# A change to a kernel

A Trainium2 kernel in raw Bass. Each change is traced through the code before it is run; then its result is given, and at the end why.

## The inputs

From the reference program:

~~~python
D_MODEL = 1024
BATCH = 1
SEQ = 512
DEPTH = 1
CHUNK = 64
Q_BLOCK = 128
CONV_DIM = D_MODEL // 2
CONV_WIDTH = 3
N_HEADS = 8
NOPE_DIM = 64
ROPE_DIM = 32
V_DIM = 64
Q_LORA = 384
KV_LORA = 256
ROPE_THETA = 10000.0
D_FF = 2816
PLE_DIM = 256
EPS = 1e-6
QK_DIM = NOPE_DIM + ROPE_DIM
SPLIT_SIZES = (CONV_DIM, CONV_DIM, CONV_DIM, Q_LORA, KV_LORA, ROPE_DIM, D_MODEL, D_MODEL)
N_IN = CONV_DIM * 3 + Q_LORA + KV_LORA + ROPE_DIM + 2 * D_MODEL
DEPTH_2 = 2
N_MIXERS = 3
EXPAND = 2
D_INNER = EXPAND * D_MODEL
GLA_HEADS = 4
GLA_DK = D_MODEL // GLA_HEADS
GLA_DV = D_INNER // GLA_HEADS
GLA_RANK = 16
GLA_GATE_NORM = 16.0
GLA_CHUNK = 64
DSA_HEADS = 16
DSA_HEAD_DIM = D_INNER // DSA_HEADS
IDX_HEADS = 8
IDX_DIM = 64
TOPK_MAX = 256
ATTN_SCALE = DSA_HEAD_DIM ** -0.5
INDEX_SCALE = (IDX_HEADS ** -0.5) * (IDX_DIM ** -0.5)
CONV_WIDTH_2 = 31
ROPE_THETA_2 = 500000.0
DSA_ROT_DIM = DSA_HEAD_DIM // 4
IDX_ROT_DIM = IDX_DIM // 4
ALPHA = (2 * DEPTH_2) ** 0.25
NORM_EPS = 1e-5
def setup_inputs(seed=0):
    out = dict(first_inputs(seed))
    for name, value in second_inputs(seed + 1).items():
        if name != "x":
            out[name + "_2"] = value
    return out
def setup_inputs(seed=0):
    import zlib
    import numpy as np
    out = dict(_drawn_inputs(seed))
    spreads = {}
    factors = {'g_q_lat': 8.0,
     'g_kv_lat': 7.359,
     'b_ffn_conv': 7.149,
     'gla_b_a_2': 7.194,
     'gla_gn_g_2': 8.0}
    for name, (base, spread) in spreads.items():
        noise = np.random.default_rng([zlib.crc32(name.encode()), seed]).standard_normal(out[name].shape)
        drawn = base * np.exp(spread * noise) if base else spread * noise
        out[name] = __import__('jax').numpy.asarray(drawn.astype(out[name].dtype))
    for name, factor in factors.items():
        out[name] = (out[name] * factor).astype(out[name].dtype)
    return out
~~~

## The kernel

This version passes the check below. Parts that the changes do not touch are left out, as marked.

~~~python
import numpy as np
from contextlib import ExitStack
import concourse.bass as bass
from concourse import mybir
F32 = mybir.dt.float32
F32R = mybir.dt.float32r
I32 = mybir.dt.int32
U32 = mybir.dt.uint32
ACT = mybir.ActivationFunctionType
ALU = mybir.AluOpType
P = 128
T = 512
QT = T // P
D = 1024
KD = D // P
# ... lines 16 to 20 left out
JF = DFF // P
# ... lines 22 to 27 left out
GH, GDK, GDV, GRANK = 4, 256, 512, 16
# ... lines 29 to 33 left out
DSA_SCALE = DHD ** -0.5
INDEX_SCALE = (IH ** -0.5) * (ID ** -0.5)
ALPHA = 4 ** 0.25
# ... lines 37 to 42 stand in the diff
          ("gla_a", 6), ("gla", 16 * GH - 4), ("ln1", 2), ("ple2", KD),
          ("idx", 7), ("dsa", 3 * DH),
          ("ln2", 2), ("ple3", KD)]
U0 = {}
_n = 0
for _name, _count in STAGES:
    U0[_name] = _n
# ... lines 50 to 52 left out
RAW = 4
SLOTS = 2
# ... lines 55 to 62 left out
def attn_unit(name):
    return U0["attn"] + ATTN_UNITS.index(name)
# ... lines 65 to 139 left out
    def __init__(self, sem, names, n=1):
        self.sem, self.names, self.n = sem, names, n
        self.per = len(names)
        self.credit = max(self.per, 1)
        self.total = self.credit + n * self.per
        self.next = 0
    def at(self, name, i=0):
        return i * self.per + (self.credit + self.names.index(name) + 1)
    def done(self, ins, name):
        assert self.names[self.next] == name, (self.names[self.next], name)
        self.next = (self.next + 1) % self.per
        ins.then_inc(self.sem, 1)
# ... lines 152 to 156 left out
def build(nc, ins, out):
    ctx = ExitStack()
    with ctx:
        def sb(name, shape, dt):
            return ctx.enter_context(nc.sbuf_tensor(name, shape, dt))
        def sem(name):
            return ctx.enter_context(nc.semaphore(name))
        raw = sb("raw", [P, RAW, 8 * P], F32)
        w_hi = sb("w_hi", [P, SLOTS, 8, P], F32R)
        w_lo = sb("w_lo", [P, SLOTS, 8, P], F32R)
        op_hi = sb("op_hi", [P, KD, T], F32R)
        op_lo = sb("op_lo", [P, KD, T], F32R)
        h = sb("h", [P, KD, T], F32)[:, :, :]
        area = nc.alloc_sbuf_tensor_at("area", [P, 2 * KD * T], F32R, offset=nc.sbuf_base)
        eb = sb("eb", [P, 2 * KD, T], F32)
# ... lines 172 to 178 stand in the diff
        row_parts = sb("row_parts", [P, 2 * QT], F32R)[:, :]
        row_mask = sb("row_mask", [P, 2 * QT], F32)[:, 0:QT]
        ones_r = nc.alloc_sbuf_tensor_at("ones_r", [P, P], F32R, offset=nc.sbuf_base + 4 * C0["tri"])[:, :]
        cst = sb("cst", [P, CONSTS], F32)
        gain = sb("gain", [P, GAINS], F32)
        st = sb("st", [P, 64], F32)
        ps = [ctx.enter_context(nc.psum_tensor(f"bank{b}", [P, T], F32)) for b in range(8)]
# ... lines 186 to 188 left out
        def gcol(name, i):
            return gain[:, bass.ds(G0[name] + i, 1)]
        ident, ones = const("ident"), const("ones")[:, 0:P]
        rs, acc, sq = fx[:, 0, :], fx[:, 1, :], fx[:, 2, :]
        total_hi, total_lo = total[:, 2 * T:3 * T], total[:, 0:T]
        row_home = {"lat": total[:, T:2 * T], "res1": total[:, 0:T], "ln2": total[:, 0:T]}
        def pair(at, n, x=r2):
# ... lines 196 to 202 left out
        ob_hi, ob_lo = pair(0, 4)
# ... lines 204 to 209 left out
        ya_hi, ya_lo = pair(8, 4)
        mix_hi, mix_lo = pair(16, 8)
        f_hi, f_lo = pair(0, HJ)
        p_hi, p_lo = pair(24, 2)
# ... lines 214 to 219 stand in the diff
        gv_hi, gv_lo = pair(8, 4)
        at_hi, at_lo = pair(16, 3)
        ga_hi, ga_lo = pair(22, 5)
        x2_hi, x2_lo = pair(0, 8)
        def oz_hi(n):
            return op_hi[:, n] if n < KD else x2_hi[:, n - KD]
        def oz_lo(n):
            return op_lo[:, n] if n < KD else x2_lo[:, n - KD]
# ... lines 228 to 292 left out
        landed = [sem(f"landed{r}") for r in range(RAW)]
        hi_ready = sem("hi_ready")
        half_hi, half_ready = sem("half_hi"), sem("half_ready")
        split_ready = sem("split_ready")
        unit_done = sem("unit_done")
# ... lines 298 to 305 left out
        v_in = [sem(f"v_in{k}") for k in range(2)]
        wi_in = sem("wi_in")
        turned_hi = sem("turned_hi")
# ... lines 309 to 314 stand in the diff
            S[name] = {"act": Steps(sem(f"act_{name}"), act, n), "dve": Steps(sem(f"dve_{name}"), dve, n),
                       "pe": Steps(sem(f"pe_{name}"), pe, n)}
        M8 = range(KD)
        stage("start", 1,
              [f"{a}{m}" for m in M8 for a in ("hi", "sq")] + ["sumh", "sqrt", "sin", "abs"],
              [f"{a}{m}" for m in M8 for a in ("lo", "acc") if (a, m) != ("acc", 0)]
              + ["pos", "suml", "ang0", "turn", "whole", "red1", "red2", "red3", "clip", "rs"],
              ["sum"])
        LB = range(5)
        stage("lat", 1,
              [f"sq{b}" for b in LB[:4]] + ["sqrt_q", "sq4", "hi0", "hi1", "sqrt_kv", "hi2", "turned", "hi3", "hi4", "cos"],
              ["z0", "z1", "z2", "acc1", "acc2", "z3", "quarter", "sin0", "mask", "rs_q", "high_q", "low_q", "rows_q", "z4", "n0", "n1", "acc4", "lo1", "n2", "lo0",
# ... lines 327 to 329 left out
        V4 = range(QT)
        stage("attn", 1,
              ["qf_0", "k0h", "k1h", "kh_0", "kh_1", "qh_0"] + [f"vh{t}" for t in V4] + sum([attn_act(p) for p in range(NH // 2)], []),
# ... lines 333 to 341 stand in the diff
              + [x for m in range(0, KD, 2) for x in ([f"hi{m}", f"hi{m + 1}"] if m else []) + [f"{a}{m + n}" for n in range(2) for a in ("k", "sq")]]
              + ["sqrt2", "row2"],
              ["rs"] + [x for m in range(0, KD, 2) for x in [f"{a}{m + n}" for n in range(2) for a in ("sc", "h")]
                        + [f"lo{m}", f"lo{m + 1}"] + [f"w{n}" for n in (m - 2, m - 1) if n > 0]] + [f"w{KD - 2}", f"w{KD - 1}", "rs2", "high2", "low2", "rows2"],
              ["e0", "sum", "e1", "root", "e2", "sum2", "turn2", "row2"])
        for half in (0, 1):
            stage(f"up{half}", HJ, ["g0", "ge", "v0", "hi"],
# ... lines 349 to 435 left out
        def ple_stage(name, t):
            first = ["g0", "g1", "hi0", "g2", "hi1", "t0", "g3", "hi2", "t1", "hi3", "t2", "t3"]
            late = [x for m in range(4, KD) for x in (f"g{m}", f"hi{m}", f"t{m}")]
# ... lines 439 to 452 left out
        for g, (n, first, end, tiles) in enumerate(index_groups()):
# ... lines 454 to 466 left out
            dsa_act += [f"oh_{x}" for x in dsa_late(n - DH + 2)]
        stage("dsa", 1, dsa_act,
              sum([dsa_slot(DSA_DVE, n) + [f"ol_{x}" for x in dsa_late(n - DH + 3)] for n in range(-3, DH)], []),
# ... lines 470 to 476 stand in the diff
        def ln_column(n):
            return st[:, 32 + 4 * n:36 + 4 * n]
        def row_column(bank):
# ... lines 480 to 492 left out
        def enter(eng, who, name, others=("act", "dve", "pe"), after=None):
            k = ORDER.index(name)
            if k:
                before = S[after or ORDER[k - 1]][who]
                eng.wait_ge(before.sem, before.total)
            mine = S[name][who]
            eng.sem_inc(mine.sem, mine.credit)
            for other in others:
                if other != who:
# ... lines 502 to 507 stand in the diff
                sp.dma_start(raw[:, r, :], ins["weights"][bass.ds(u, 1)].rearrange("a p n -> (a p) n")).then_inc(landed[r], 16)
            def load_attn(name, r):
                if name[0] == "c":
                    load_from(U0["attn"] + int(name[1:]) + NH, r)
                    return
                if name[0] == "h":
                    n = int(name[1:])
                    blocks = raw[:, r, 0:5 * P].rearrange("p (k n) -> p k n", n=P)
                    def columns(at, head, first, width, some, done):
                        source = ins["weights"][U0["attn"] + head, :, 0:5 * P].rearrange("p (k n) -> p k n", n=P)
                        sp.dma_start(blocks[:, some, at:at + width], source[:, some, first:first + width]).then_inc(done, 16)
# ... lines 519 to 532 left out
                for b in range(2):
                    o = (3 + int(name[1])) * P + b * VD
                    sp.dma_start(raw[:, r, 0:T].rearrange("p (a b n) -> p b a n", b=2, n=VD)[:, b], heads[:, b, :, o:o + VD]).then_inc(v_in[int(name[1])], 16)
            def load_dsa(u, name, r):
# ... lines 537 to 542 left out
                else:
# ... lines 544 to 546 left out
                    sp.dma_start(raw[:, r, :].rearrange("p (a n) -> p a n", a=2),
                                 ins["weights"][first:first + 2, :, o:o + 4 * P].rearrange("a p n -> p a n")).then_inc(landed[r], 16)
            def load_from(u, r):
                sp.dma_start(raw[:, r, :], ins["weights"][u]).then_inc(landed[r], 16)
            def load_rank(u, r):
                sp.dma_start(raw[0:32, r, :], ins["weights"][u, 0:32]).then_inc(landed[r], 16)
                for g in range(1, QT):
                    sp.dma_start(raw[32 * g:32 * g + 32, r, :], ins["weights"][u, 0:32]).then_inc(rank_in, 16)
            def load_index_keys(r):
                keys, weights = U0["idx"] + 3, U0["idx"] + 6
                blocks = raw[:, r, :].rearrange("p (k n) -> p k n", n=P)
                sp.dma_start(blocks[:, :, ID:ID + IH], ins["weights"][weights].rearrange("p (k n) -> p k n", n=P)[:, :, 0:IH]).then_inc(wi_in, 16)
                sp.wait_ge(wi_in, 16)
                sp.dma_start(blocks[:, :, 0:ID], ins["weights"][keys].rearrange("p (k n) -> p k n", n=P)[:, :, 0:ID]).then_inc(landed[r], 16)
# ... lines 561 to 564 left out
            sp.dma_start(raw[:, 0, 0:4 * P], ins["weights"][0, :, 0:4 * P]).then_inc(first_in, 16)
            sp.dma_start(h[:, 0], ins["x"][0]).then_inc(x_first, 16)
            sp.dma_start(raw[:, 0, 4 * P:8 * P], ins["weights"][0, :, 4 * P:8 * P]).then_inc(landed[0], 16)
# ... lines 568 to 573 left out
            early, late = C0["mla_bias"], C0["inv_freq"]
            sp.dma_start(cst[:, 0:early], ins["consts"][:, 0:early]).then_inc(cst_in, 16)
            sp.dma_start(cst[:, late:], ins["consts"][:, late:]).then_inc(cst_in, 16)
# ... lines 577 to 580 left out
            sp.dma_start(cst[:, early:late], ins["consts"][:, early:late]).then_inc(cst_rest, 16)
# ... lines 582 to 648 left out
            for who in ("act", "dve", "pe"):
                sp.wait_ge(end[who].sem, end[who].total)
            sp.wait_ge(out_sem, 16 * KD)
        @block.gpsimd
        def _(pool):
            values = [attn_unit("V0"), attn_unit("V1")]
            pairs = [attn_unit(f"h{n}") for n in range(0, NH, 2)]
            queries = [attn_unit(f"h{n}") for n in range(1, NH, 4)]
            def missing(u):
                return sum(x % RAW == u % RAW and u > x for x in values)
            halves = [*range(HALVED), *sorted(attn_unit(f"c{n}") for n in range(3 * JC)), U0["gla_a"]]
            def split_half(u, r):
# ... lines 661 to 663 left out
                pool.sem_inc(pool_held, 1)
                def part(at, end, hi_done, ready, count):
                    hi, lo = [w[:, s].rearrange("p k n -> p (k n)")[:, at:end] for w in (w_hi, w_lo)]
                    pool.tensor_scalar(hi, raw[:, r, at:end], 1.0, 0.0, ALU.mult, ALU.add).then_inc(hi_done, 1)
                    pool.wait_ge(hi_done, count)
                    pool.tensor_tensor(lo, raw[:, r, at:end], hi.bitcast(F32), ALU.subtract).then_inc(ready, 1)
# ... lines 670 to 674 left out
            def split(u, r, free, w=8 * P, at=0, done=None):
                s = r % SLOTS
                if free:
                    pool.wait_ge(unit_done, done or u - (SLOTS - 1))
                hi = w_hi[:, s].rearrange("p k n -> p (k n)")[:, at:w]
                lo = w_lo[:, s].rearrange("p k n -> p (k n)")[:, at:w]
                pool.sem_inc(pool_held, 1)
                pool.tensor_scalar(hi, raw[:, r, at:w], 1.0, 0.0, ALU.mult, ALU.add).then_inc(hi_ready, 1)
                pool.wait_ge(hi_ready, u + 1)
                pool.tensor_tensor(lo, raw[:, r, at:w], hi.bitcast(F32), ALU.subtract).then_inc(split_ready, 1)
            def split_turned_keys(u, r):
# ... lines 686 to 689 left out
                hi, both = [w[:, s].rearrange("p k n -> p (k n)") for w in (w_hi, w_lo)]
                pool.sem_inc(pool_held, 1)
                pool.tensor_scalar(hi, raw[:, r, :], 1.0, 0.0, ALU.mult, ALU.add).then_inc(hi_ready, 1)
                pool.tensor_scalar(of(both, 0), of(raw[:, r, :], 0), 1.0, 0.0, ALU.mult, ALU.add).then_inc(turned_hi, 1)
                pool.wait_ge(hi_ready, u + 1)
                pool.tensor_tensor(of(both, 1), of(raw[:, r, :], 0), of(hi.bitcast(F32), 0), ALU.subtract).then_inc(split_ready, 1)
            def split_rank_down(u, r):
                x = raw[:, r, :].rearrange("p (k n) -> p k n", n=P)[:, :, 0:32]
                hi, lo = rank_down[:, :, 0:32], rank_down[:, :, 32:64]
                pool.sem_inc(pool_held, 1)
                pool.tensor_scalar(hi, x, 1.0, 0.0, ALU.mult, ALU.add).then_inc(hi_ready, 1)
                pool.wait_ge(hi_ready, u + 1)
                pool.tensor_tensor(lo, x, hi.bitcast(F32), ALU.subtract).then_inc(split_ready, 1)
            def split_rank_up(u, r):
                pool.wait_ge(rank_in, 16 * (QT - 1))
                pool.sem_inc(pool_held, 1)
                pool.tensor_scalar(rank_up, raw[:, r, :], 1.0, 0.0, ALU.mult, ALU.add).then_inc(hi_ready, 1)
                pool.wait_ge(hi_ready, u + 1)
                rows = slice(32, 64)
                pool.tensor_tensor(rank_up[rows], raw[rows, r, :], rank_up[rows].bitcast(F32), ALU.subtract).then_inc(split_ready, 1)
                pool.wait_ge(split_ready, u + 1)
            first, rounds = -(-U0["mix"] // RAW), LOADS // RAW
            rank_round = gla_low_unit // RAW
            for u in range(first * RAW):
                r = u % RAW
                if u in values:
                    pool.wait_ge(v_in[values.index(u)], 32)
                    split(u, r, True, T)
                else:
# ... lines 719 to 721 left out
                    pool.wait_ge(landed[r], 16 * (u // RAW + 1 - missing(u)))
# ... lines 723 to 728 left out
                    if u == U0["lat"] + 5:
                        split_turned_keys(u, r)
                        continue
                    split(u, r, u >= SLOTS, 5 * P if u in pairs else 3 * P if u in queries else 8 * P, 4 * P if u in halves else 0)
            def split_rounds(some):
                with pool.Fori(*some) as k:
# ... lines 735 to 741 stand in the diff
                    pool.wait_ge(S["ple1"]["dve"].sem, S["ple1"]["dve"].at("sqb"))
                    split_half(u, u % RAW)
                    split(u, u % RAW, False, at=4 * P)
# ... lines 745 to 747 left out
                elif u == gla_up_unit:
# ... lines 749 to 756 left out
            for u in range(ln1_round * RAW, ln1_end * RAW):
                pool.wait_ge(landed[u % RAW], 16 * (u // RAW + 1 - missing(u)))
                split(u, u % RAW, True, at=4 * P if u == U0["ln1"] else 2 * P if u == U0["ln1"] + 1 else 0)
            split_rounds((ln1_end, rounds))
            for u in range(rounds * RAW, LOADS):
                pool.wait_ge(landed[u % RAW], 16 * (u // RAW + 1 - missing(u)))
                split(u, u % RAW, True)
        @block.tensor
        def _(pe):
            def split_mm(o, ah, al, bh, bl, start, stop, skip=False):
                pe.matmul(o, ah, bh, start=start, stop=False, skip_group_check=skip)
                pe.matmul(o, ah, bl, start=False, stop=False, skip_group_check=skip)
                return pe.matmul(o, al, bh, start=False, stop=stop, skip_group_check=skip)
            def blocks(o, s, kbs, xh, xl, stop=True, start=True):
                for n, (kb, k) in enumerate(kbs):
                    mm = split_mm(o, w_hi[:, s, kb], w_lo[:, s, kb], xh[:, k], xl[:, k],
                                  start and n == 0, stop and n == len(kbs) - 1)
                return mm
            def unit(u, parity, bank, xh=op_hi, xl=op_lo):
                pe.wait_ge(split_ready, u + 1)
                blocks(ps[bank][:, :], parity, [(k, k) for k in range(8)], xh, xl).then_inc(unit_done, 1)
# ... lines 778 to 788 left out
            def row(out, column, start=True):
# ... lines 790 to 797 left out
            def first_block():
                pe.wait_ge(half_hi, 1)
                pe.wait_ge(a.sem, a.at("hi0"))
                for m in range(4):
                    pe.matmul(ps[m][:, :], w_hi[:, 0, m], op_hi[:, 0], start=True, stop=False)
                pe.wait_ge(d.sem, d.at("lo0"))
# ... lines 804 to 828 left out
            z.done(pe.matmul(ps[4][:, :], still_tile, total_lo, start=False, stop=True), "sum")
# ... lines 830 to 848 left out
            z.done(row_spread(ps[7][:, :], "lat", still_tile), "root_q")
# ... lines 850 to 854 left out
            pe.wait_ge(d.sem, d.at("lo1"))
# ... lines 856 to 944 left out
            z.done(row_spread(ps[4][:, :], "lat", still_tile), "root_kv")
# ... lines 946 to 962 left out
            for p in range(NH // 2):
# ... lines 964 to 1005 left out
                mla_turn(3, y)
                mla_turn(2, y)
                conv_unit(c + 2, 5, 8)
# ... lines 1009 to 1041 stand in the diff
            pe.wait_ge(split_ready, u + 1)
# ... lines 1043 to 1049 stand in the diff
                u = U0["wo"] + m
                pe.wait_ge(split_ready, u + 1)
                if m >= 3:
                    pe.wait_ge(a.sem, a.at(f"sq{m - 3}"))
                unit(u, u % 2, m % 3, mix_hi, mix_lo)
            def ple_part(name, m, bank, xh, xl, parts=range(2)):
                z, u = S[name]["pe"], U0[name]
# ... lines 1057 to 1065 left out
            pe.wait_ge(split_ready, U0["res1"] + 1)
# ... lines 1067 to 1073 left out
            pe.wait_ge(d.sem, d.at("rs"))
# ... lines 1075 to 1107 left out
            blocks(ps[4][:, :], u % 2, [(KD - 1, KD - 1)], op_hi, op_lo, start=False).then_inc(unit_done, 1)
# ... lines 1109 to 1136 left out
                pe.wait_ge(up_d.sem, up_d.at("lo", HJ - 2))
# ... lines 1138 to 1153 left out
                                        pe.wait_ge(up_d.sem, up_d.at("lo", HJ - 1))
# ... lines 1155 to 1171 left out
                                    pe.wait_ge(up_d.sem, up_d.at("lo", HJ - 1))
# ... lines 1173 to 1208 left out
            pe.wait_ge(d.sem, d.at("rs"))
# ... lines 1210 to 1228 left out
            for half, x in enumerate(("sqa", "sqb")):
                pe.wait_ge(ple_d.sem, ple_d.at(x))
                total = column_sum(4, fx[:, 11, :], False, True, range(2 * half, 2 * half + 2))
            z.done(total, "sum")
            z.done(early_part(0, (1,)), "q0")
            pe.wait_ge(d.sem, d.at("rs"))
# ... lines 1235 to 1348 left out
            def gla_project(p, first=0, end=KD):
                oh, ol = gla_gated_out(p)
                name = "" if p == GH - 1 else f"_{p}"
                stage = S["ln1" if p == GH - 1 else "gla"]
# ... lines 1353 to 1431 left out
                pe.wait_ge(d.sem, d.at("rs"))
# ... lines 1433 to 1435 left out
            def ln_blockwise(u0, name):
                a, d = S[name]["act"], S[name]["dve"]
                n = len(ln_tiles(name))
                late = [(n - 2) % 3, (n - 1) % 3]
# ... lines 1440 to 1510 left out
            before_a, before = S["ple2"]["act"], S["ple2"]["dve"]
            a, d, z = enter(pe, "pe", "idx", ())
            u = U0["idx"]
            pe.wait_ge(before_a.sem, before_a.at("t1"))
# ... lines 1515 to 1687 left out
        def _(act):
            def hi(steps, name, o, i_):
                steps.done(act.activation(o, i_, ACT.Copy), name)
# ... lines 1691 to 1724 left out
            act.wait_ge(z.sem, z.at("sum"))
# ... lines 1726 to 1816 left out
            act.wait_ge(unit_done, attn_unit("V1") + 1)
            for t in range(QT):
                hi(a, f"vh{t}", av_hi[:, t], by_head(ps[3 + t][:, :]))
            for p in range(NH // 2):
# ... lines 1821 to 1861 left out
                mla_key_high(x + 2)
                mla_key_high(y + 2)
                mla_turned_high(3, y)
# ... lines 1865 to 1880 stand in the diff
            load_roots()
            def wo_out(m):
                a.done(act.activation(fbuf[:, m], ps[m % 3][:, :], ACT.Copy), f"f{m}")
# ... lines 1884 to 1887 left out
            for m in range(KD - 1):
                act.wait_ge(unit_done, U0["wo"] + m + 1)
                wo_out(m)
                wo_square(m)
            act.wait_ge(unit_done, U0["wo"] + KD)
# ... lines 1893 to 1905 left out
            act.wait_ge(z.sem, z.at("sum"))
# ... lines 1907 to 1923 left out
            for half in (0, 1):
                name = f"up{half}"
                a, d, z = enter(act, "act", name)
                def ffn_block(i, banks):
                    for n, x in enumerate("gv"):
# ... lines 1929 to 1932 left out
                        a.done(act.activation(fx[:, 5 + n, :], ps[banks + n][:, :], ACT.Identity, bias=gcol("b_ffn_conv", blk),
                                              scale=gcol("conv_ffn_w", blk + 4 * JF)), f"{x}0")
                        if n == 0:
                            act.wait_ge(d.sem, d.at("g2", i))
# ... lines 1937 to 1978 left out
                act.wait_ge(z.sem, z.at("sum"))
# ... lines 1980 to 2371 left out
        def _(dve):
            def lo(steps, name, o, src, high):
                steps.done(dve.tensor_tensor(o, src, high.bitcast(F32), ALU.subtract), name)
            def mul(steps, name, o, x, y):
                steps.done(dve.tensor_tensor(o, x, y, ALU.mult), name)
            def add(steps, name, o, x, y):
                steps.done(dve.tensor_tensor(o, x, y, ALU.add), name)
            def stt(steps, name, o, x, s, y, op0, op1):
                steps.done(dve.scalar_tensor_tensor(out=o, in0=x, scalar=s, in1=y, op0=op0, op1=op1), name)
            def sync(steps, name, i=0):
                dve.wait_ge(steps.sem, steps.at(name, i))
            def at(tile, i):
                return tile[:, bass.ds(i, 1), :].rearrange("p a t -> p (a t)")
# ... lines 2385 to 2477 left out
            lat = fx[:, 3:8, :]
# ... lines 2479 to 2484 left out
            def low_part(b):
                sync(a, f"hi{b}")
                o_hi, o_lo = (qn_hi[:, b], qn_lo[:, b]) if b < 3 else (kvn_hi[:, b - 3], kvn_lo[:, b - 3])
# ... lines 2488 to 2615 left out
            def conv_scaled(step, j):
# ... lines 2617 to 2619 left out
                dve.wait_ge(unit_done, attn_unit(f"c{n}") + 1)
# ... lines 2621 to 2643 left out
            for p in range(NH // 2):
# ... lines 2645 to 2689 left out
                mla_out_low(y)
                if p % 2 == 0:
                    mla_mask(0, x + 2)
# ... lines 2693 to 2721 stand in the diff
                    lo(d, f"pl{n}", o_lo[:, n], raws[n], o_hi[:, n])
            a, d, z = enter(dve, "dve", "wo")
            d.done(dve.tensor_copy(ones_r, ones), "ones")
# ... lines 2725 to 2765 left out
            for half in (0, 1):
                name = f"up{half}"
                a, d, z = enter(dve, "dve", name)
                def ffn_block(i, ready, banks):
                    for n, x in enumerate("gv"):
                        c, y = ps[banks + n], fx[:, 5 + n, :]
                        blk = i + (half * HJ + n * JF)
                        dve.wait_ge(unit_done, ready[n])
# ... lines 2774 to 2905 left out
            gate_a, gate_d = a, d
# ... lines 2907 to 3080 left out
            def layer_norm(name, k, ready, bank):
                a, d, z = enter(dve, "dve", name, ())
                total, squares, mean, spread_root = (ps[b][:, :] for b in LN_BANKS[name])
# ... lines 3084 to 3146 left out
                def low(m):
# ... lines 3148 to 3345 left out
def weight_units(a):
# ... lines 3347 to 3349 left out
        at = 0
# ... lines 3351 to 3359 left out
        for at, c, n in pieces:
# ... lines 3361 to 3399 left out
    for half in range(2):
        first = half * HJ
# ... lines 3402 to 3408 left out
        for m in range(0, KD, 2):
            both = np.concatenate([col(down, m * P), col(down, (m + 1) * P)], axis=1)
# ... lines 3411 to 3507 left out
~~~

## The check

Each version is built for the chip and then run in the instruction-level simulator with its race detector on. The run must end, and the outputs must be finite and agree with the reference within bounds. A version can fail by a data race, a semaphore race, a deadlock, NaN or inf, wrong values, a read of memory that it has not written, or a refusal by the build. The simulator fills memory that was never written with NaN and refuses most reads of bytes that still belong to an earlier tile.

## Change 1, to the kernel above

~~~diff
--- before.py
+++ after.py
@@ -37,6 +37,8 @@
 NORM_EPS = 1e-5
 MASKED = -1.0e30
 TAKEN = -3.0e38
+EARLY_HALF, LATE_HALF = slice(0, T // 2), slice(T // 2, T)
+SEVEN = 7
 STAGES = [("lat", 6), ("attn", NH - 2 + 3 * JC + 2), ("mix", 3 * KD), ("wo", KD), ("res1", 1),
           ("up0", 2 * HJ), ("down0", 12), ("up1", 2 * HJ), ("down1", 12),
           ("res2", 1), ("ple1", KD), ("res3", 1),
@@ -172,7 +174,7 @@
         ebuf = eb[:, 0:8, :]
         fbuf = eb[:, 8:16, :]
         r2 = sb("r2", [P, 32 * T], F32R)
-        total = nc.alloc_sbuf_tensor_at("total", [P, 3 * T], F32R, offset=nc.sbuf_base)
+        total = nc.alloc_sbuf_tensor_at("total", [P, 12 * T], F32R, offset=nc.sbuf_base)
         fx = sb("fx", [P, 12, T], F32)
         rope_cos = sb("rope_cos", [P, 3, T], F32)
         rope_sin = sb("rope_sin", [P, 3, T], F32)
@@ -214,6 +216,50 @@
         p_early_hi, p_early_lo = pair(0, 2)
         p_raw = [rope_cos[:, 0, :], rope_sin[:, 0, :]]
         p_again = [h[:, 0, :], rope_sin[:, 0, :]]
+        def half_tiles(x, first, n):
+            return x[:, first * T:(first + n) * T].rearrange("p (k t) -> p k t", t=T // 2)
+        def whole_tiles(x, first, n):
+            return x[:, first * T:(first + n) * T].rearrange("p (k t) -> p k t", t=T)
+        first_hi, first_lo = half_tiles(area, 0, 2), half_tiles(area, 2, 2)
+        third_hi, third_lo = half_tiles(area, 4, 2), half_tiles(area, 6, 2)
+        mixed_hi, mixed_lo = whole_tiles(area, 8, 4), whole_tiles(area, 12, 4)
+        GATED = range(2, KD)
+        def gate_unit(m):
+            return U0["mix"] + 3 * m
+        def seven_slot(m, t):
+            s = m % 2
+            at = ((s, 0), (s, 1), 1, 9, (1 - s, 0), (1 - s, 1), 1)[t]
+            if t in (2, 3, 6):
+                return [total[:, x * T:(x + 1) * T].rearrange("p (k n) -> p k n", n=P) for x in (at, at + 1)]
+            return w_hi[:, at[0], 4 * at[1]:4 * at[1] + 4], w_lo[:, at[0], 4 * at[1]:4 * at[1] + 4]
+        def seven_flat(m, t):
+            return [x.rearrange("p k n -> p (k n)") for x in seven_slot(m, t)]
+        def weight_quarter(m, row, column):
+            return raw[:, (gate_unit(m) + row) % RAW, column * T:(column + 1) * T]
+        def seven_source(m, t):
+            return (weight_quarter(m, 0, 0), ps[4][:, :], ps[5][:, :], weight_quarter(m, 0, 1), ps[4][:, :], ps[5][:, :], weight_quarter(m, 1, 1))[t]
+        def seven_tokens(t, k):
+            if t in (1, 4):
+                return (first_hi[:, k], first_lo[:, k]) if t == 1 else (third_hi[:, k], third_lo[:, k])
+            x = (op_hi[:, k], op_lo[:, k]) if t == 0 else (op_hi[:, 4 + k], op_lo[:, 4 + k]) if t in (3, 5) else (mixed_hi[:, k], mixed_lo[:, k])
+            some = LATE_HALF if t in (5, 6) else EARLY_HALF
+            return x[0][:, some], x[1][:, some]
+        both_bank, apart_bank = ps[1], ps[0]
+        def out_banks(m):
+            return (ps[6], ps[7]) if m % 2 else (ps[2], ps[3])
+        def gate_tiles(m):
+            return fx[:, 3 + 2 * (m % 2), :], fx[:, 4 + 2 * (m % 2), :]
+        kept_both = fx[:, 7, :]
+        def kept_late(m):
+            return fx[:, 8, LATE_HALF if m % 2 else EARLY_HALF]
+        def upper_tokens(j):
+            return fx[:, 1 + j % 2, :]
+        def lower_tokens(j):
+            return ps[j % 2]
+        def third_tokens(j):
+            return fx[:, 11, LATE_HALF if j % 2 else EARLY_HALF]
+        def mixed_tokens(j):
+            return fx[:, 9 + j % 2, :]
         rank_up = r2[:, 8 * T:10 * T]
         rank_down = r2[:, 10 * T:11 * T].rearrange("p (k n) -> p k n", n=64)
         go_hi, go_lo = pair(0, 4)
@@ -309,6 +355,7 @@
         keys_in, queries_in = sem("keys_in"), sem("queries_in")
         rank_in = sem("rank_in")
         pool_held, dve_held = sem("pool_held"), sem("dve_held")
+        sum_ready, part_hi, raw_part, sum_part, part_done = (sem(n) for n in ("sum_ready", "part_hi", "raw_part", "sum_part", "part_done"))
         cleared = sem("cleared")
         S = {}
         def stage(name, n, act, dve, pe):
@@ -333,9 +380,20 @@
               ["k0l", "k1l", "ss_0", "qc_0", "sw_0", "qa_0", "kl_0", "kl_1", "ct_0", "ql_0"] + [f"vl{t}" for t in V4]
               + sum([attn_period(ATTN_DVE, p) for p in range(NH // 2)], []),
               ["q_0"] + sum([attn_period(ATTN_PE, p) for p in range(NH // 2)], []))
-        stage("mix", KD // 2,
-              sum([[f"sa{x}", f"sb{x}", f"hi{x}"] for x in "ab"], []),
-              sum([[f"{a}{x}" for a in ("ga", "gb", "ma", "mb", "mx", "lo")] for x in "ab"], []), [])
+        TM = range(4)
+        stage("tmix", 1,
+              ["x0", "y0", "x1", "y1"] + [x for j in TM for x in [f"third{j}", f"first{j}", f"mixed{j}"] + ([f"x{j + 2}", f"y{j + 2}"] if j < 2 else [])],
+              [x for j in range(5) for x in ([f"t{n}{j}" for n in (3, 1, 2, 4)] if j < 4 else []) + ([f"{n}{j - 1}" for n in ("lthird", "lfirst", "lmixed")] if j else [])],
+              [])
+        mix_act, mix_dve = ["sa0", "sb0"], ["ga0", "gb0"]
+        for m in GATED:
+            mix_act += [f"sa{m - 1}", f"sb{m - 1}", f"k1{m}", f"k2{m}"] + ([f"hi{m - 1}", f"k5{m}"] if m > 2 else ["hi0", f"k5{m}", "hi1"])
+            mix_dve += [f"ga{m - 1}", f"gb{m - 1}"]
+            mix_dve += [f"{x}{m - 1}" for x in ("ma", "mb", "mx")] + [f"u{m}", f"lo{m - 1}", f"g{m}"] if m > 2 else [
+                "ma0", "mb0", "mx0", "u2", "lo0", "g2", "ma1", "mb1", "mx1", "lo1"]
+        mix_act += [f"sa{KD - 1}", f"sb{KD - 1}", f"hi{KD - 1}"]
+        mix_dve += [f"{x}{KD - 1}" for x in ("ga", "gb", "ma", "mb", "mx", "lo")]
+        stage("mix", 1, mix_act, mix_dve, [])
         stage("wo", 1, ["ph0", "ph1"] + [f"{a}{m}" for m in range(KD - 1) for a in ("f", "sq")] + [f"sq{KD - 1}", f"f{KD - 1}"],
               ["ones", "pl0", "pl1"] + [f"v{m}" for m in range(1, KD)], [])
         stage("res1", 1, ["e0", "sqrt", "e1", "hi0", "e2", "e3", "hi1"]
@@ -470,7 +528,7 @@
               sum([dsa_slot(DSA_PE, n) for n in range(-2, DH)], []))
         ln_stage("ln2")
         ple_stage("ple3", False)
-        ORDER = ["start", "lat", "attn", "mix", "wo", "res1", "up0", "rope", "down0", "up1", "down1", "res2",
+        ORDER = ["start", "lat", "attn", "tmix", "mix", "wo", "res1", "up0", "rope", "down0", "up1", "down1", "res2",
                  "ple1", "res3", "gla_a", "gla", "ln1", "ple2", "idx", "dsa", "ln2", "ple3"]
         value_rows, weight_rows = fx[:, 2, :], fx[0:IH, 1, :]
         LN_BANKS = {"ln1": (6, 5, 4, 5), "ln2": (7, 6, 5, 4)}
@@ -502,6 +560,13 @@
                     eng.wait_ge(S[name][other].sem, S[name][other].credit)
             return S[name]["act"], S[name]["dve"], S[name]["pe"]
         block = ctx.enter_context(nc.Block())
+        def gate_landed(u):
+            values = [attn_unit("V0"), attn_unit("V1")]
+            return landed[u % RAW], 16 * (u // RAW + 1 - sum(x % RAW == u % RAW for x in values))
+        def product_done(m, t):
+            return (part_done, (SEVEN - 1) * (m - GATED[0]) + t + 1) if t < SEVEN - 1 else (unit_done, gate_unit(m) + 2)
+        def parts_before(m, n):
+            return n * (m - GATED[0])
         @block.sync
         def _(sp):
             def load(u, r):
@@ -735,7 +800,26 @@
                     for r in range(RAW):
                         pool.wait_ge(landed[r], k * 16 + (16 - 16 * missing(first * RAW + r)))
                         split(k * RAW + r, r, True)
-            split_rounds((first, rank_round - 1))
+            split_rounds((first, gate_unit(GATED[0]) // RAW))
+            for m in GATED:
+                for t in (0, 3, 6):
+                    hi, lo = seven_flat(m, t)
+                    pool.wait_ge(part_hi, parts_before(m, SEVEN) + t + 1)
+                    low = pool.tensor_tensor(lo, seven_source(m, t), hi.bitcast(F32), ALU.subtract)
+                    if t < SEVEN - 1:
+                        low.then_inc(raw_part, 1)
+                    else:
+                        low.then_inc(split_ready, 2)
+                u = gate_unit(m) + 2
+                pool.sem_inc(hi_ready, 2)
+                pool.wait_ge(landed[u % RAW], 16 * (u // RAW + 1 - missing(u)))
+                pool.wait_ge(*product_done(m, 1))
+                split(u, u % RAW, False)
+            after = -(-U0["wo"] // RAW)
+            for u in range(U0["wo"], after * RAW):
+                pool.wait_ge(landed[u % RAW], 16 * (u // RAW + 1 - missing(u)))
+                split(u, u % RAW, True)
+            split_rounds((after, rank_round - 1))
             for u in range((rank_round - 1) * RAW, (rank_round + 2) * RAW):
                 pool.wait_ge(landed[u % RAW], 16 * (u // RAW + 1 - missing(u)))
                 if u == U0["gla_a"]:
@@ -1009,33 +1093,56 @@
                 mla_values(y)
             def mix_out(u, s, m):
                 pe.wait_ge(split_ready, u + 1)
-                blocks(ps[4 * m + 2][:, :], s, [(k, k) for k in range(4)], ya_hi, ya_lo)
-                blocks(ps[4 * m + 3][:, :], s, [(4 + k, k) for k in range(4)], ob_hi, ob_lo).then_inc(unit_done, 1)
-            def mix_pair(i):
-                for m in range(2):
-                    u = i * 6 + (U0["mix"] + 3 * m)
-                    if m:
-                        pe.wait_ge(d.sem, d.at("lob", i - 1))
-                    unit(u, m, 4 * m)
-                    unit(u + 1, 1 - m, 4 * m + 1)
-                    mix_out(u + 2, m, m)
-                pe.wait_ge(d.sem, d.at("loa", i))
+                ya_bank, ob_bank = out_banks(m)
+                blocks(ya_bank[:, :], s, [(k, k) for k in range(4)], ya_hi, ya_lo)
+                blocks(ob_bank[:, :], s, [(4 + k, k) for k in range(4)], ob_hi, ob_lo).then_inc(unit_done, 1)
+            def seven(m, t, out, start=False, stop=False):
+                hi, lo = seven_slot(m, t)
+                if t == 6:
+                    pe.wait_ge(split_ready, gate_unit(m) + 2)
+                elif t in (0, 3):
+                    pe.wait_ge(raw_part, parts_before(m, 2) + t // 3 + 1)
+                else:
+                    pe.wait_ge(sum_part, parts_before(m, 4) + {1: 1, 2: 2, 4: 3, 5: 4}[t])
+                for k in range(4):
+                    x_hi, x_lo = seven_tokens(t, k)
+                    mm = split_mm(out, hi[:, k], lo[:, k], x_hi, x_lo, start and k == 0, stop and k == 3, True)
+                if t < SEVEN - 1:
+                    mm.then_inc(part_done, 1)
+                else:
+                    mm.then_inc(unit_done, 2)
+            def gate_pair(m):
+                both, early, late = both_bank[:, EARLY_HALF], apart_bank[:, EARLY_HALF], apart_bank[:, LATE_HALF]
+                seven(m, 0, both, start=True)
+                seven(m, 1, late, start=True)
+                pe.wait_ge(a.sem, a.at(f"k1{m}"))
+                seven(m, 2, both)
+                seven(m, 3, early)
+                pe.wait_ge(a.sem, a.at(f"k2{m}"))
+                seven(m, 4, both)
+                pe.wait_ge(a.sem, a.at(f"k5{m}"))
+                seven(m, 5, late, stop=True)
+                pe.wait_ge(d.sem, d.at(f"u{m}"))
+                seven(m, 6, both, stop=True)
             u = U0["mix"]
             pe.wait_ge(split_ready, u + 3)
             blocks(ps[4][:, :], u % 2, [(k, k) for k in range(2)], op_hi, op_lo, stop=False)
             attn_d = d
-            a, d, z = enter(pe, "pe", "mix", ())
+            a, d, z = enter(pe, "pe", "mix", (), "attn")
             blocks(ps[4][:, :], u % 2, [(k, k) for k in range(2, KD)], op_hi, op_lo, start=False).then_inc(unit_done, 1)
             unit(u + 3, (u + 3) % 2, 5)
             pe.wait_ge(attn_d.sem, attn_d.at(f"clo_{JC - 1}"))
             for m in range(2):
                 mix_out(u + 4 + m, (u + m) % 2, m)
-            pe.wait_ge(d.sem, d.at("loa", 0))
-            with pe.Fori(1, KD // 2) as i:
-                mix_pair(i)
+            tokens_d = S["tmix"]["dve"]
+            pe.wait_ge(tokens_d.sem, tokens_d.total)
+            for m in GATED:
+                pe.wait_ge(d.sem, d.at(f"gb{m - 1}"))
+                gate_pair(m)
+                pe.wait_ge(d.sem, d.at(f"lo{m - 2}"))
+                mix_out(gate_unit(m) + 2, m % 2, m)
             mix_d = S["mix"]["dve"]
-            mix_last = KD // 2 - 1
-            pe.wait_ge(mix_d.sem, mix_d.at("loa", mix_last))
+            pe.wait_ge(mix_d.sem, mix_d.at(f"gb{KD - 1}"))
             a, d, z = enter(pe, "pe", "wo", ())
             early, late = [(k, k) for k in range(KD - 1)], [(KD - 1, KD - 1)]
             u = U0["wo"]
@@ -1043,7 +1150,7 @@
             blocks(ps[0][:, :], u % 2, early, mix_hi, mix_lo, stop=False)
             pe.wait_ge(split_ready, u + 2)
             blocks(ps[1][:, :], (u + 1) % 2, early[:2], mix_hi, mix_lo, stop=False)
-            pe.wait_ge(mix_d.sem, mix_d.at("lob", mix_last))
+            pe.wait_ge(mix_d.sem, mix_d.at(f"lo{KD - 1}"))
             blocks(ps[0][:, :], u % 2, late, mix_hi, mix_lo, start=False).then_inc(unit_done, 1)
             blocks(ps[1][:, :], (u + 1) % 2, early[2:] + late, mix_hi, mix_lo, start=False).then_inc(unit_done, 1)
             for m in range(2, KD):
@@ -1865,16 +1972,79 @@
                 mla_turned_high(2, y)
                 mla_query_high(x + 2)
                 mla_out_high(y)
-            a, d, z = enter(act, "act", "mix")
+            attn_d, attn_z = d, z
+            a, d, z = enter(act, "act", "mix", ("dve", "pe"), "attn")
+            ta, td, tz = enter(act, "act", "tmix", (), "attn")
             load_p(ins["p"])
-            with act.Fori(0, KD // 2) as i:
-                for m, x in enumerate("ab"):
-                    for n, g in enumerate(("a", "b")):
-                        act.wait_ge(d.sem, d.at(f"g{g}{x}", i))
-                        t = fx[:, 3 + 2 * m + n, :]
-                        a.done(act.activation(t, t, ACT.Sigmoid), f"s{g}{x}")
-                    act.wait_ge(d.sem, d.at(f"mx{x}", i))
-                    hi(a, f"hi{x}", mix_hi[:, bass.ds(i * 2 + m, 1), :].rearrange("p a t -> p (a t)"), ps[4 * m + 3][:, :])
+            def tokens_in(j):
+                if j >= 2:
+                    act.wait_ge(td.sem, td.at(f"lfirst{j - 2}"))
+                ta.done(act.activation(upper_tokens(j), h[:, j], ACT.Copy, scale=gcol("g_mix_pre", j)), f"x{j}")
+                act.wait_ge(*((td.sem, td.at(f"t4{j - 2}")) if j >= 2 else (d.sem, d.at(f"g{'ab'[j]}0"))))
+                ta.done(act.activation(lower_tokens(j)[:, :], h[:, 4 + j], ACT.Copy, scale=gcol("g_mix_pre", 4 + j)), f"y{j}")
+            def tokens_high(j):
+                for x, ready, o, src in (("third", "t3", third_hi[:, j], third_tokens(j)), ("first", "t1", first_hi[:, j], upper_tokens(j)[:, LATE_HALF]),
+                                         ("mixed", "t4", mixed_hi[:, j], mixed_tokens(j))):
+                    act.wait_ge(td.sem, td.at(f"{ready}{j}"))
+                    hi(ta, f"{x}{j}", o, src)
+            def gate_sigmoid(m):
+                for t, g in zip(gate_tiles(m), "ab"):
+                    act.wait_ge(d.sem, d.at(f"g{g}{m}"))
+                    a.done(act.activation(t, t, ACT.Sigmoid), f"s{g}{m}")
+            def mixed_high(m):
+                act.wait_ge(d.sem, d.at(f"mx{m}"))
+                hi(a, f"hi{m}", mix_hi[:, m], out_banks(m)[1][:, :])
+            def seven_high(m, t):
+                first = m == GATED[0]
+                if t in (0, 1):
+                    act.wait_ge(*((unit_done, gate_unit(m) - 1) if first else product_done(m - 1, 4 + t)))
+                elif t in (4, 5):
+                    act.wait_ge(unit_done, gate_unit(m))
+                elif t == 6:
+                    act.wait_ge(*product_done(m, 2))
+                elif first:
+                    act.wait_ge(td.sem, td.total)
+                else:
+                    act.wait_ge(*product_done(m - 1, 6 if t == 2 else 3))
+                if t in (0, 3, 6):
+                    act.wait_ge(*gate_landed(gate_unit(m) + t // 6))
+                else:
+                    act.wait_ge(sum_ready, parts_before(m, 4) + {1: 2, 2: 2, 4: 3, 5: 4}[t])
+                act.activation(seven_flat(m, t)[0], seven_source(m, t), ACT.Copy).then_inc(part_hi, 1)
+            def seven_kept(name, m, t, o, x):
+                act.wait_ge(*product_done(m, t))
+                a.done(act.activation(o, x, ACT.Copy), f"{name}{m}")
+            act.wait_ge(attn_d.sem, attn_d.total)
+            tokens_in(0)
+            tokens_in(1)
+            gate_sigmoid(0)
+            act.wait_ge(attn_z.sem, attn_z.total)
+            for j in range(4):
+                tokens_high(j)
+                if j < 2:
+                    tokens_in(j + 2)
+            for m in GATED:
+                seven_high(m, 0)
+                if m == GATED[0]:
+                    gate_sigmoid(m - 1)
+                    seven_high(m, 1)
+                else:
+                    seven_high(m, 1)
+                    gate_sigmoid(m - 1)
+                seven_high(m, 2)
+                seven_high(m, 3)
+                both = both_bank[:, EARLY_HALF]
+                seven_kept("k1", m, 0, kept_both[:, EARLY_HALF], both)
+                seven_high(m, 4)
+                seven_high(m, 5)
+                seven_kept("k2", m, 2, kept_both[:, LATE_HALF], both)
+                mixed_high(m - 1 if m > GATED[0] else m - 2)
+                seven_kept("k5", m, 3, kept_late(m), apart_bank[:, LATE_HALF])
+                seven_high(m, 6)
+                if m == GATED[0]:
+                    mixed_high(m - 1)
+            gate_sigmoid(KD - 1)
+            mixed_high(KD - 1)
             a, d, z = enter(act, "act", "wo")
             act.wait_ge(unit_done, U0["wo"])
             split_p(a, 2, p_early_hi)
@@ -2693,29 +2863,90 @@
                     mla_mask(1, x + 2)
                 sync(a, f"chi_{p}")
                 lo(d, f"clo_{p}", ya_lo[:, p], conv_y, ya_hi[:, p])
-            a, d, z = enter(dve, "dve", "mix")
-            def mix_column(i, m, x, gate_a, gate_b, both):
-                u = i * 6 + U0["mix"]
-                ga, gb = fx[:, 3 + 2 * m, :], fx[:, 4 + 2 * m, :]
-                dve.wait_ge(unit_done, u + gate_a)
-                mul(d, f"ga{x}", ga, ps[4 * m][:, :], rs)
-                dve.wait_ge(unit_done, u + gate_b)
-                mul(d, f"gb{x}", gb, ps[4 * m + 1][:, :], rs)
-                dve.wait_ge(unit_done, u + both)
-                sync(a, f"sa{x}", i)
-                mul(d, f"ma{x}", ga, ps[4 * m + 2][:, :], ga)
-                sync(a, f"sb{x}", i)
-                mixed = ps[4 * m + 3][:, :]
-                mul(d, f"mb{x}", mixed, mixed, gb)
-                sync(d, f"mb{x}", i)
-                add(d, f"mx{x}", mixed, mixed, ga)
-                sync(a, f"hi{x}", i)
-                lo(d, f"lo{x}", at(mix_lo, i * 2 + m), mixed, at(mix_hi, i * 2 + m))
-            mix_column(0, 0, "a", 1, 2, 5)
-            mix_column(0, 1, "b", 3, 4, 6)
-            with dve.Fori(1, KD // 2) as i:
-                for m, x in enumerate("ab"):
-                    mix_column(i, m, x, 3 * m + 1, 3 * m + 2, 3 * m + 3)
+            attn_d = d
+            a, d, z = enter(dve, "dve", "mix", ("act", "pe"), "attn")
+            ta, td, tz = enter(dve, "dve", "tmix", (), "attn")
+            def gate_scaled(m, ready_a, ready_b):
+                banks = (apart_bank, both_bank) if m != 1 else (ps[4], ps[5])
+                for g, x, bank, ready in zip("ab", gate_tiles(m), banks, (ready_a, ready_b)):
+                    dve.wait_ge(*ready)
+                    mul(d, f"g{g}{m}", x, bank[:, :], rs)
+            def mix_both(m):
+                (x, y), (ya_bank, ob_bank) = gate_tiles(m), out_banks(m)
+                dve.wait_ge(unit_done, U0["mix"] + 5 + m if m < 2 else gate_unit(m) + 3)
+                sync(a, f"sa{m}")
+                mul(d, f"ma{m}", x, ya_bank[:, :], x)
+                sync(a, f"sb{m}")
+                mul(d, f"mb{m}", ob_bank[:, :], ob_bank[:, :], y)
+                sync(d, f"mb{m}")
+                add(d, f"mx{m}", ob_bank[:, :], ob_bank[:, :], x)
+            def mix_low(m):
+                sync(a, f"hi{m}")
+                lo(d, f"lo{m}", mix_lo[:, m], out_banks(m)[1][:, :], mix_hi[:, m])
+            def tokens_mixed(j):
+                upper, lower, third, mixed = upper_tokens(j), lower_tokens(j), third_tokens(j), mixed_tokens(j)
+                sync(ta, f"y{j}")
+                td.done(dve.tensor_tensor(third, lower[:, LATE_HALF], upper[:, LATE_HALF], ALU.subtract), f"t3{j}")
+                td.done(dve.tensor_tensor(upper[:, LATE_HALF], upper[:, LATE_HALF], upper[:, EARLY_HALF], ALU.subtract), f"t1{j}")
+                sync(td, f"t1{j}")
+                td.done(dve.tensor_tensor(mixed[:, EARLY_HALF], lower[:, LATE_HALF], upper[:, LATE_HALF], ALU.subtract), f"t2{j}")
+                sync(td, f"t2{j}")
+                td.done(dve.tensor_tensor(mixed[:, LATE_HALF], lower[:, EARLY_HALF], mixed[:, EARLY_HALF], ALU.subtract), f"t4{j}")
+            def tokens_low(j):
+                for x, o_lo, src, o_hi in (("third", third_lo[:, j], third_tokens(j), third_hi[:, j]), ("first", first_lo[:, j], upper_tokens(j)[:, LATE_HALF], first_hi[:, j]),
+                                           ("mixed", mixed_lo[:, j], mixed_tokens(j), mixed_hi[:, j])):
+                    sync(ta, f"{x}{j}")
+                    lo(td, f"l{x}{j}", o_lo, src, o_hi)
+            def seven_sum(m, n):
+                before = parts_before(m, 4)
+                if n == 0:
+                    dve.wait_ge(*gate_landed(gate_unit(m)))
+                    dve.wait_ge(*gate_landed(gate_unit(m) + 1))
+                elif n == 1:
+                    dve.wait_ge(sum_ready, before + 1)
+                o, x, y = ((ps[4], weight_quarter(m, 1, 0), weight_quarter(m, 1, 1)), (ps[5], ps[4][:, :], weight_quarter(m, 0, 0)),
+                           (ps[4], weight_quarter(m, 0, 0), weight_quarter(m, 1, 0)), (ps[5], weight_quarter(m, 0, 1), ps[5][:, :]))[n]
+                dve.wait_ge(sum_part, before + n - 2 + 1 if n >= 2 else before)
+                dve.tensor_tensor(o[:, :], x, y, ALU.subtract if n else ALU.add).then_inc(sum_ready, 1)
+            def seven_low(m, t):
+                hi, lo = seven_flat(m, t)
+                dve.wait_ge(part_hi, parts_before(m, SEVEN) + t + 1)
+                dve.tensor_tensor(lo, seven_source(m, t), hi.bitcast(F32), ALU.subtract).then_inc(sum_part, 1)
+            gate_scaled(0, (unit_done, U0["mix"] + 1), (unit_done, U0["mix"] + 2))
+            for j in range(5):
+                if j < 4:
+                    tokens_mixed(j)
+                if j:
+                    tokens_low(j - 1)
+            for m in GATED:
+                if m == GATED[0]:
+                    gate_scaled(m - 1, (unit_done, U0["mix"] + 3), (unit_done, U0["mix"] + 4))
+                    sync(d, f"gb{m - 1}")
+                seven_sum(m, 0)
+                seven_sum(m, 1)
+                if m > GATED[0]:
+                    gate_scaled(m - 1, product_done(m - 1, 5), product_done(m - 1, 6))
+                seven_low(m, 1)
+                seven_sum(m, 2)
+                seven_low(m, 2)
+                seven_sum(m, 3)
+                seven_low(m, 4)
+                mixed = m - 1 if m > GATED[0] else m - 2
+                mix_both(mixed)
+                seven_low(m, 5)
+                dve.wait_ge(*product_done(m, 4))
+                sync(a, f"k5{m}")
+                add(d, f"u{m}", both_bank[:, LATE_HALF], both_bank[:, EARLY_HALF], kept_late(m))
+                mix_low(mixed)
+                dve.wait_ge(*product_done(m, 5))
+                sync(a, f"k2{m}")
+                add(d, f"g{m}", apart_bank[:, :], apart_bank[:, :], kept_both)
+                if m == GATED[0]:
+                    mix_both(m - 1)
+                    mix_low(m - 1)
+            gate_scaled(KD - 1, product_done(KD - 1, 5), product_done(KD - 1, 6))
+            mix_both(KD - 1)
+            mix_low(KD - 1)
             def split_p(a, d, o_hi=p_hi, o_lo=p_lo, raws=p_raw):
                 for n in range(2):
                     sync(a, f"ph{n}")
~~~

### Trace

1. The diff, hunk by hunk.
- Constants: `EARLY_HALF`, `LATE_HALF`, `SEVEN`.
- `total` grows to 12*T, at the offset where `fx` is allocated next.
- Helpers: token tiles in `area`, weight slots in `w_hi`/`w_lo` and `total` tiles 1, 2, 9, 10, and banks 0 to 7.
- Five new semaphores: `sum_ready`, `part_hi`, `raw_part`, `sum_part`, `part_done`.
- Stage lists: new `tmix`, `mix` unrolled, ORDER extended.
- Wait helpers `gate_landed`, `product_done`, `parts_before`.
- Pool: low parts of products 0, 3, 6, then the split of the third unit.
- PE: `seven`, `gate_pair`, new waits before `wo`.
- ACT: token copies, high parts, kept partial sums.
- DVE: token differences, weight sums, low parts, recombination.

2. Algebra. Weights are A11 = quarter(0,0), A12 = (0,1), A21 = (1,0), A22 = (1,1); tokens are B11 to B22. `seven_sum` gives S1 = A21+A22, S2 = S1-A11, S3 = A11-A21, S4 = A12-S2. The tokens are T1 = B12-B11, T2 = B22-T1, T3 = B22-B12, and B21-T2 as the fourth. `both` early collects P1+S2T2+S3T3+A22(B21-T2), which is C21. `u` puts U3+P5 in its late half, C22. `g` adds kept P1 and U2 to apart, giving P1+P2 and U2+P5+P3, C11 and C12. The signs are right.

3. PSUM bits. Product 0 starts on bank 1 and product 1 starts on bank 0's late half. Does product 3, without start, add to stale data in bank 0's early half? The Trainium skill's PSUM page says first_mm clears the whole bank's bits in the written quadrants, so the first write overwrites there. DVE's write to `both` late is followed only by product 6 on the early half. The values hold.

4. Space and overlays. `total` uses `alloc_sbuf_tensor_at` at the offset that `fx` then takes, 12 tiles over 12 tiles. Tiles 1, 2 are the upper tokens and 9, 10 the mixed ones; for m=2 `seven_high` waits `td.total` before overwriting either pair. Growth is nil.

5. Unit counts. U0["mix"] = 6+20 = 26 if NH=8 and JC=4, which the stated sizes give. `gate_unit(2)` = 32, divisible by RAW, so the round loop covers 28 to 31. At m=2 product 6's low part adds 2, making `split_ready` 34; the split of unit 34 makes 35, and `mix_out` waits 35. `unit_done` goes 32, 34, 35. At m=7, gate_unit is 47: 49, then 50. Unit 50 follows in slot 0, waiting for 49, after products 4 and 5 of m=7 used slot 0. These agree.

6. Slots. m=2 has s=0; high 0 waits `unit_done` 31, which is `mix_out` 0, also slot 0. High 4 and 5 use slot 1 and wait 32. Unit 34 has r=2, slot 0, and waits product 1. For m=3, high 0 and 1 use slot 1 and wait `product_done(2, 4)` and `(2, 5)`; high 2 waits product 6, high 3 waits product 3. At m=7 the same holds with s=1. No slot is overwritten early.

7. Can the order block? m=2: ACT emits high 0, sigmoid 1, high 1, 2, 3, k1, high 4, 5, k2, hi0, k5, high 6, hi1. High 4 needs `sum_ready` 3, whose DVE sum needs low 1, after high 1. hi0 needs mx0, which DVE reaches after low 4. PE product 4 needs k2, product 5 needs k5, product 6 needs u2 and Pool. m=3: DVE sums first, then `gate_scaled(2)`; PE runs `mix_out(2)` after lo0, then waits gb2. The assertion lists match these orders. No cycle appears in the printed lines. Waits on `pool_held` or on old `mix` step names, if any, stand in lines left out.

8. Bank sharing between engines. ACT's high 1 reads bank 4 only at `sum_ready` count 2, after DVE's sum 1 stopped reading it. Sum 2 writes bank 4 after low 1, while ACT reads bank 5. k5 reads bank 0 after product 3 while PE is on bank 1; `u` follows product 4 while PE is on bank 0; `g` follows product 5 while PE is on bank 1. Each access waits for its counterpart.

9. Operand rules. Each DVE instruction has at most one PSUM input: sum 3 has raw and bank 5, t4 has bank and `mixed`, `u` has bank 1 and `kept_late`. Pool touches only raw and SBUF slots. All legal.

10. Token stage. t1 to t2 and t2 to t4 have `sync(td, ...)`. Low parts wait for ACT, which waited for t1, t3, t4. x2 waits lfirst0; y2 waits t40. t1 overwrites the upper late half that t3 just read, with no wait between them; t1 reads that half itself and overwrites it in place.

11. Same-engine reads after writes on DVE. Is each `g{m}` ordered before `ga{m}`? `g{m}` writes `apart_bank`; `gate_scaled(m)` reads it.
For m=2 to 6 the next trip runs `seven_sum(m+1, 0)` and `(m+1, 1)` first. The latter waits `sum_ready` at before+1, the increment of a later DVE instruction, so on a FIFO engine `g{m}` has completed.
For m=7 no next trip exists. The sequence is `dve.wait_ge(*product_done(m, 5))`, `sync(a, f"k2{m}")`, `add(d, f"g{m}", apart_bank[:, :], apart_bank[:, :], kept_both)`, loop end, then `gate_scaled(KD - 1, product_done(KD - 1, 5), ...)`: a wait on `part_done` 6*5+6 = 36 again, already met, then `mul` from `apart_bank`. No wait names g7 or anything after it.

12. Does something else close it? `product_done(7, 6)` comes from PE after u7, not g7, and stands after the `ga7` instruction. `k2` is older. The Trainium skill's VectorE page says the drain does not make a same-engine read after write safe; a semaphore or an intervening DVE op each remove the stale read that it measured on trn2, and neither stands here. This same code does place `sync(d, f"mb{m}")` before reading what mb wrote. The read of all 512 columns of bank 0 is unordered with g7's write.

13. `gb7` against u7: it waits product 6, and PE waited `u7` before issuing it. That one is ordered, which leaves only `ga7`.

14. Weighing. The algebra, counts, slots and bank turns hold. The one fault met is at the last tile: `ga7` reads bank 0 right after g7 writes it on DVE, with no semaphore between. It is present on every schedule, and a race detector should report it before any value comparison. A hidden count on `pool_held` is possible but unseen. The forecast is a data race.

Verdict before the run: it fails with a data race (chance of passing: 17 in 100).

### Result

The version failed with a data race.

~~~text
RaceCondition: Single-core race (core 0)
READ(bank0) without proper synchronization with prior op WRITE(bank0) which is DVE instruction #403, but this READ is only synchronized with DVE instructions through #400.
Prior Instruction I-13421 : DVE TensorTensor wait:S[act_mix]>=79 out=[dt.float32@bank0_set:[[512, 128], [1, 512]]] in=[dt.float32@bank0_set:[[512, 128], [1, 512]], dt.float32@fx_set+3584:[[6144, 128], [1, 512]]] op=AluOpType.add  update:S[dve_mix]++1
Current Instruction I-13423 : DVE TensorTensor wait:S[part_done]>=36 out=[dt.float32@fx_set+2560:[[6144, 128], [1, 512]]] in=[dt.float32@bank0_set:[[512, 128], [1, 512]], dt.float32@fx_set:[[6144, 128], [1, 512]]] op=AluOpType.mult  update:S[dve_mix]++1
~~~

## Trying a fix

Step 11 found this fault. Prior I-13421 is `g7`, a write of `bank0` (DVE #403); current I-13423 is `ga7`, waiting only for `part_done` 36 and ordered with DVE through #400. A wait for `g7` itself before the last `gate_scaled` closes it; earlier trips have the `sum_ready` wait.

~~~diff
--- before.py
+++ after.py
@@ -2945,4 +2945,5 @@
                     mix_both(m - 1)
                     mix_low(m - 1)
+            sync(d, f"g{KD - 1}")
             gate_scaled(KD - 1, product_done(KD - 1, 5), product_done(KD - 1, 6))
             mix_both(KD - 1)
~~~

The wait on `dve_mix` at `g7` is met only once the add into bank 0 is complete, so `ga7` then reads ordered data. It names a step already issued by the same engine, so it cannot block, and no count or space changes. The risk is what the stopped run never reached: the last products' hand-over to `wo`, reuse of `fx` tiles by left-out code, and the final values after the seven-product sums. The printed waits there appear to hold. Chance of passing: 83 in 100.

The patched version passed the check.

The patched version passed, so the run confirms the wait for `g7` as the cure and that `wo` and the final values hold behind it in the simulator; it was not run on a chip. The added wait orders that write before `ga7` and gives up no overlap that the data allowed. The `part_done` wait kept beside it adds no order, with or without the patch, because DVE had already waited for product 5 before `g7`.

## Why change 1 failed

The deciding rule is that program order on DVE alone does not make a read after a write safe, as the Trainium skill's VectorE page also says. Before the change no gate product read a bank that DVE had just written: `mix_column` read banks filled by PE and waited for `unit_done`.

The page reports stale reads of a tile's tail and of a `[P,1]` scalar. This version was not run on a chip, so whether `ga7` would read stale data there is open.

The trace in hindsight. The forecast was right. Steps 11 and 12 decided it and hold: they name the producer, the reader and the wait that orders neither.

Recounted: `U0["mix"]` is 26, `gate_unit(2)` is 32 and `gate_unit(7)` is 47, as step 5 has them; step 11's exemption of m = 2 to 6 also holds, through the `sum_ready` wait of `seven_sum(m+1, 1)`.

Step 5 took NH=8 and JC=4 from the input sizes, and step 7 left `pool_held` open because lines of the kernel are left out. The patched version's pass settles that no unseen wait broke the check.

To carry over. When a loop's tail call is peeled out after the last trip, check that a read of what the same engine wrote is still ordered after that write, by a wait that covers the write or an explicit drain; inside the loop, a wait in the next trip may have supplied the order.
